# A change to a kernel

A Trainium2 kernel in raw Bass. Each change is traced through the code before it is run; then its result is given, and at the end why.

## The inputs

From the reference program:

~~~python
D_MODEL = 1024
BATCH = 1
SEQ = 1024
DEPTH = 1
ML_H = 4
ML_HD = D_MODEL // 8
ML_W = ML_H * ML_HD
ML_CONV = 4
ML_CHUNK = 64
ATT_H = 8
ATT_KV = 2
ATT_HD = 64
ATT_W = ATT_H * ATT_HD
WINDOW = 128
ATT_BLOCK = WINDOW
ROPE_THETA = 10000.0
MIX_W = ML_W + ATT_W
IN_COLS = 4 * ML_W + 2 * ML_H + ATT_W + 2 * ATT_KV * ATT_HD
D_FF = 2816
FFN_CONV = 3
N_MOD = 6
RMS_EPS = 1e-6
HEAD_DIM = 64
N_Q_HEADS = 8
N_KV_HEADS = 2
Q_PER_KV = N_Q_HEADS // N_KV_HEADS
ATTN_WIDTH = N_Q_HEADS * HEAD_DIM
KV_WIDTH = N_KV_HEADS * HEAD_DIM
ROPE_PAIRS = HEAD_DIM // 4
Q_BLOCK = 128
POOL_WINDOWS = (2, 4, 8, 16)
N_POOL_GROUPS = len(POOL_WINDOWS)
POOL_WIDTH = D_MODEL - ATTN_WIDTH
POOL_GROUP_DIM = POOL_WIDTH // N_POOL_GROUPS
MIX_WIDTH = ATTN_WIDTH + POOL_WIDTH
IN_WIDTH = ATTN_WIDTH + 2 * KV_WIDTH + POOL_WIDTH
D_FF_2 = ((8 * D_MODEL // 3 + 255) // 256) * 256
GRID_W = 64
EPS = 1e-6
_drawn_inputs = setup_inputs
def setup_inputs(seed=0):
    out = dict(first_inputs(seed))
    for name, value in second_inputs(seed + 1).items():
        if name != "x":
            out[name + "_2"] = value
    return out
def setup_inputs(seed=0):
    import zlib
    import numpy as np
    out = dict(_drawn_inputs(seed))
    spreads = {}
    factors = {'pre_mix_g': 3.751,
     'ml_conv_b': 8.0,
     'ml_i_b': 200.0,
     'ml_norm_g': 7.46,
     'attn_sinks': 8.0,
     'attn_norm_g': 4.042,
     'post_mix_g': 3.787,
     'pre_ffn_g': 2.773,
     'ffn_conv_b': 6.994,
     'post_ffn_g': 3.962,
     'norm1_g_2': 2.774,
     'q_norm_g_2': 8.0,
     'k_norm_g_2': 8.0,
     'pool_b_2': 6.442,
     'pool_scale_2': 3.127,
     'norm2_g_2': 7.709}
    for name, (base, spread) in spreads.items():
        noise = np.random.default_rng([zlib.crc32(name.encode()), seed]).standard_normal(out[name].shape)
        drawn = base * np.exp(spread * noise) if base else spread * noise
        out[name] = __import__('jax').numpy.asarray(drawn.astype(out[name].dtype))
    for name, factor in factors.items():
        out[name] = (out[name] * factor).astype(out[name].dtype)
    return out
~~~

## The kernel

This version passes the check below. Parts that the changes do not touch are left out, as marked.

~~~python
import math
from contextlib import ExitStack
import concourse.bass as bass
from concourse import mybir
F32 = mybir.dt.float32
F32R = mybir.dt.float32r
ALU = mybir.AluOpType
ACT = mybir.ActivationFunctionType
AX = mybir.AxisListType
P = 128
D = 1024
T = 1024
DK = D // P
NB = T // P
HALF = 512
FF = 2816
FT = FF // P
ML_H = 4
ML_W = ML_H * P
GATE_COL = 4 * ML_W
# ... lines 21 to 30 left out
N_FF = 3 * FT
# ... lines 32 to 69 left out
        self.eng, self.sem, self.n, self.box = eng, sem, start[0], start
# ... lines 71 to 80 left out
def block_kernel(nc, a, out):
    ctx = ExitStack()
    with ctx:
        def sb(name, shape, dt=F32):
            return ctx.enter_context(nc.sbuf_tensor(name, shape, dt))
        sems, cleared = {}, []
        def sem(name):
            if name not in sems:
                sems[name] = cleared.pop() if cleared else ctx.enter_context(nc.semaphore(name))
            return sems[name]
# ... lines 91 to 97 left out
        identF = sb("identF", [P, P])
# ... lines 99 to 102 left out
        causal = sb("causal", [P, P])
# ... lines 104 to 109 left out
        with nc.sbuf_tensor("row_hi", [P, RING * D], F32) as row_hi:
            pass
        whi = sb("whi", [P, RING, D], F32R)
        with nc.sbuf_tensor("row_lo", [P, RING * D], F32) as row_lo:
            pass
        wlo = sb("wlo", [P, RING, D], F32R)
        with nc.sbuf_tensor("chunk_work", [P, DK * T], F32) as chunk_work:
            pass
        hhi = sb("hhi", [P, DK, T], F32R)
        with nc.sbuf_tensor("lead_work", [P, DK * T], F32) as lead_work:
# ... lines 120 to 125 left out
        with nc.sbuf_tensor("arena_lead", [P, (FREE_KB - 32 - ATT_KB) * 256], F32), \
             nc.sbuf_tensor("query_operand", [P, ATT_KB * 256], F32R) as att_r, \
             nc.sbuf_tensor("hid_hi", [P, 4, T], F32R) as hidhi, \
             nc.sbuf_tensor("hid_lo", [P, 4, T], F32R) as hidlo:
            pass
        arena = sb("arena", [P, FREE_KB * 256])
        def ar(kb, *shape):
            n = 1
            for s in shape:
                n *= s
            v = arena[:, kb * 256:kb * 256 + n]
            if len(shape) == 2:
                return v.rearrange("p (a b) -> p a b", b=shape[1])
            return v
        ps = [ctx.enter_context(nc.psum_tensor(f"ps{i}", [P, T], F32)) for i in range(4)]
        up, down = ps[0:2], ps[2:4]
# ... lines 142 to 144 left out
        q_parts = nc.dram_tensor("query_parts", (P, NB, 4, 2, P), F32, kind="Internal").ap()
# ... lines 146 to 149 left out
        s_dve, s_pool = sem("dve_step"), sem("pool_step")
# ... lines 151 to 189 left out
        def ff_source(w, base, wg, wv, v0, wd):
            r = w.off - base
            if r < 4:
                kind, pair = r, 0
            elif r >= N_FF - 2:
                kind, pair = 4 + r - (N_FF - 2), FT - 2
            else:
                g, kind = (r - 4) // 6, (r - 4) % 6
# ... lines 198 to 302 left out
        par_turned, par_copied, c_done = sem("params_turned"), sem("params_copied"), sem("c_turned")
        x_turned, x_copied, x_squared, x_summed = sem("x_turned"), sem("x_copied"), sem("x_squared"), sem("x_summed")
        squares, x_sums = lead_work[:, :].rearrange("p (k t) -> p k t", t=T), up[0][:, :]
# ... lines 306 to 325 left out
        class Norm:
# ... lines 327 to 346 left out
            def act(self, act):
# ... lines 348 to 357 left out
                for k in range(DK):
                    act.wait_ge(self.scaled, last * DK + k + 1)
                    if self.shift is None:
                        ins = nc.scalar.activation(hhi[:, k, :], cbuf[:, k % 2, :], ACT.Copy)
                    else:
                        ins = nc.scalar.activation(hhi[:, k, :], cbuf[:, k % 2, :], ACT.Identity, bias=self.shift(k))
# ... lines 364 to 373 left out
            def dve(self, dve):
                src, y, last = self.src, self.y, self.rounds - 1
# ... lines 376 to 389 left out
                for k in range(DK + 1):
# ... lines 391 to 396 left out
                    if k >= 1:
                        j = k - 1
                        dve.wait_ge(self.op_hi, j + 1)
                        if self.shift is None:
                            ins = nc.vector.tensor_tensor(hlo[:, j, :], cbuf[:, j % 2, :],
                                                          hhi[:, j, :].bitcast(F32), ALU.subtract)
                        else:
                            ins = nc.vector.scalar_tensor_tensor(
# ... lines 405 to 410 left out
        with nc.Block("setup") as block:
            @block.gpsimd
            def _(pool):
# ... lines 414 to 436 left out
            def _(sp):
# ... lines 438 to 458 left out
                for g in range(2):
                    src = a["w_in"][0].rearrange("(k p) c -> p k c", p=P)[:, :, GATE_COL + 4 * g:GATE_COL + 4 * g + 4]
# ... lines 461 to 464 left out
            def _(pe):
# ... lines 466 to 502 left out
            def _(act):
# ... lines 504 to 509 left out
                for name, k in PAR_ROWS:
                    if not name.startswith("pad"):
                        src = srcs[name] if name in srcs else a[name].rearrange("a (j p) -> (a j) p", p=P)
# ... lines 513 to 533 left out
            def _(dve):
# ... lines 535 to 562 left out
        class HalfNorm:
# ... lines 564 to 596 left out
            def square(self, act, r, k, h, src):
# ... lines 598 to 602 left out
                nc.scalar.activation(cbuf[:, self.slot(r, k), tok], src[:, tok], ACT.Square).then_inc(self.squared[r], 1)
# ... lines 604 to 620 left out
            def rstd(self, r, h):
                return self.sums(0, h) if r < self.rounds - 1 else cbuf[:, 2, half(h)]
            def act_rstd(self, act, r, h):
# ... lines 624 to 627 left out
                act.wait_ge(self.log_done, self.logs)
# ... lines 629 to 646 left out
            def dve_operands(self, dve, h, ks):
                tok, n0 = half(h), h * DK
                for k in ks:
                    if k == 0:
                        dve.wait_ge(self.rstd_done[-1], h + 1)
                    if k < DK:
                        if k >= 2:
                            dve.wait_ge(self.op_lo, n0 + k - 1)
                        nc.vector.scalar_tensor_tensor(out=cbuf[:, k % 2, tok], in0=self.src[:, k, tok], scalar=self.gain(k),
                                                       in1=self.rstd(self.rounds - 1, h), op0=ALU.mult,
                                                       op1=ALU.mult).then_inc(self.scaled, 1)
                    if k >= 1:
                        j = k - 1
                        dve.wait_ge(self.op_hi, n0 + j + 1)
                        if self.shift is None:
                            ins = nc.vector.tensor_tensor(hlo[:, j, tok], cbuf[:, j % 2, tok],
                                                          hhi[:, j, tok].bitcast(F32), ALU.subtract)
                        else:
                            ins = nc.vector.scalar_tensor_tensor(
                                out=hlo[:, j, tok], in0=cbuf[:, j % 2, tok], scalar=self.shift(j),
                                in1=hhi[:, j, tok].bitcast(F32), op0=ALU.add, op1=ALU.subtract)
                        ins.then_inc(self.op_lo, 1)
            def act_operands(self, act, h, ks):
                tok = half(h)
                for k in ks:
                    act.wait_ge(self.scaled, h * DK + k + 1)
                    if self.shift is None:
                        ins = nc.scalar.activation(hhi[:, k, tok], cbuf[:, k % 2, tok], ACT.Copy)
                    else:
                        ins = nc.scalar.activation(hhi[:, k, tok], cbuf[:, k % 2, tok], ACT.Identity, bias=self.shift(k))
                    ins.then_inc(self.op_hi, 1)
            def park(self, sp):
                for h in range(2):
                    sp.wait_ge(self.x_sum, (h + 1) * DK)
                    sp.dma_start(x_park[:, :, half(h)], self.src[:, :, half(h)]).then_inc(self.parked, 16)
            def pe_quad(self, pe, w, early=None):
# ... lines 683 to 687 left out
                for h in range(2):
                    tok = half(h)
                    for k in range(DK):
# ... lines 691 to 695 left out
                        for t in range(2):
                            s, o = (w + t) % RING, quad[t][:, tok]
                            ws = slice(k * P, (k + 1) * P)
# ... lines 699 to 714 left out
        qk, vt = ar(0, DK, T), ar(32, ML_H, T)
        hml = qk[:, 0:ML_H, :]
        cos_1, sin_1, turned_sin = ar(48, T), ar(52, T), ar(56, T)
        late_row = [ar(48 + 4 * i, D) for i in range(3)]
        late_acc = [ar(60, D), ar(64, D)]
# ... lines 720 to 723 left out
        row_z, row_i, row_a, row_w, row_m, row_c = (
            arena[0:ML_H, kb * 256:kb * 256 + T] for kb in (32, 36, 40, 44, 60, 64))
        col_space = gateF[:, :, :].rearrange("p a b -> p (a b)")
        cols = col_space[:, 0:P].rearrange("p (a c h) -> p a c h", a=4, h=ML_H)
# ... lines 728 to 733 stand in the diff
        tables_in, raw_copied, rotated, rope_step = (sem("rope1_" + x) for x in ("tables", "copied", "rotated", "steps"))
        query_hi, query_lo = sem("query_hi"), sem("query_lo")
        hi_stored = [sem("query_hi_stored0"), sem("query_hi_stored1")]
        query_hi_of = [ar(16, T).bitcast(F32R), ar(20, T).bitcast(F32R)]
# ... lines 738 to 741 left out
        gate_sum, gate_row, rows_stored = sem("gate_sum"), sem("gate_rows"), sem("gate_rows_stored")
        g_dve, g_act, g_pe = sem("gates_vector"), sem("gates_scalar"), sem("gates_turned")
# ... lines 744 to 755 left out
        def in_sp(sp):
# ... lines 757 to 759 left out
            for t in range(4, N_IN + 4):
# ... lines 761 to 768 left out
                if t == N_IN + 2:
                    sp.wait_ge(rows_stored, 16)
                    sp.wait_ge(late_reduced, 6 - ADA_FIRST)
                    for c in range(0, NB, 2):
# ... lines 773 to 778 stand in the diff
            for hf in range(2):
                tok = slice(hf * HALF, (hf + 1) * HALF)
                for k in range(DK):
# ... lines 782 to 786 left out
            def rotate(n):
# ... lines 788 to 791 left out
                for hf in range(2):
                    tok = slice(hf * HALF, (hf + 1) * HALF)
                    mm = nc.tensor.matmul(down[0][:, tok], rotA[:, :], cbuf[:, t % 4, tok], start=True, stop=True)
                mm.then_inc(rotated, 1)
            for t in range(2, N_IN):
                pe.wait_ge(up_free, t + 1)
                product(pe, up[t % 2], At(t))
                if 2 <= t <= 6:
                    rotate(t - 2)
                if t == 6:
                    pe.wait_ge(g_act, 5)
                    for i, row in enumerate((row_i, row_z, row_w, row_m)):
                        for c in range(NB):
                            at = (i * NB + c) * ML_H
                            nc.tensor.transpose(gates_out[:, at:at + ML_H], row[:, c * P:(c + 1) * P],
                                                identF[0:ML_H, 0:ML_H])
                    for h in range(ML_H):
                        mm = nc.tensor.matmul(gates_out[:, P + h * NB:P + (h + 1) * NB], selF[:, h, :],
                                              chunks(row_w)[:, :, P - 1], start=True, stop=True)
# ... lines 811 to 816 left out
        def in_act(act):
            norm_mix.act(act)
            act.wait_ge(gate_loaded, 32)
            nc.scalar.activation(gateR[:, 0, :, :], gateF[:, :, :], ACT.Copy).then_inc(gate_hi, 1)
            for t in range(2):
                split_hi(act, At(t + AHEAD))
            for t in range(N_IN):
                if t >= 2:
                    split_hi(act, At(t + AHEAD))
                if 4 <= t < 8:
# ... lines 827 to 831 left out
                    nc.scalar.activation(query_hi_of[n % 2], cbuf[:, (t - 2) % 4, :], ACT.Copy).then_inc(query_hi, 1)
                multiplied(act, At(t))
                c, acc, kind = cbuf[:, t % 4, :], up[t % 2][:, :], kind_of(t)
                if kind == "qkv":
                    if t >= 4:
                        act.wait_ge(spilled[t % 4], 16)
                    nc.scalar.activation(c, acc, ACT.Copy).then_inc(up_free, 1)
                    act.wait_ge(up_free, t + 3)
                    act.sem_inc(raw_copied, 1)
                elif kind == "conv":
# ... lines 842 to 847 left out
                                         bias=par_col("ml_conv_b", t - 6)).then_inc(tap, 1)
                    act.wait_ge(up_free, t + 3)
                    nc.scalar.activation(qk[:, t - 6, :], c, ACT.Silu).then_inc(conv, 1)
# ... lines 851 to 856 stand in the diff
                    act.wait_ge(conv, 8)
                    nc.scalar.activation(c, acc, ACT.Sigmoid).then_inc(up_free, 1)
# ... lines 859 to 864 left out
                if t == 2:
                    act.wait_ge(g_dve, 4)
                    nc.scalar.activation(row_a, row_a, ACT.Exp, scale=-1.0).then_inc(g_act, 1)
                    act.wait_ge(g_act, 1)
                    nc.scalar.activation(row_a, row_a, ACT.Ln, bias=onesF[0:ML_H, 0:1]).then_inc(g_act, 1)
                if t == 5:
                    act.wait_ge(g_dve, 12)
                    nc.scalar.activation(row_w, row_w, ACT.Exp).then_inc(g_act, 1)
                    nc.scalar.activation(row_z, row_z, ACT.Exp).then_inc(g_act, 1)
                    nc.scalar.activation(row_m, row_m, ACT.Exp, scale=-1.0).then_inc(g_act, 1)
        def in_dve(dve):
            n = [0]
            def link(ins):
                ins.then_inc(g_dve, 1)
# ... lines 879 to 901 left out
            def gates_scans():
                dve.wait_ge(g_act, 2)
# ... lines 904 to 922 left out
            for t in range(N_IN):
# ... lines 924 to 942 left out
                if t == 7:
                    dve.wait_ge(g_pe, 1)
                    nc.vector.tensor_copy(cols[:, :, :, :].rearrange("p a c h -> p (a c h)"),
                                          gates_out[:, 0:P])
                    nc.vector.tensor_copy(decay[:, :, :].rearrange("p h c -> p (h c)"),
                                          gates_out[:, P:P + ML_H * NB]).then_inc(g_dve, 1)
# ... lines 949 to 963 left out
        def in_pool(pool):
# ... lines 965 to 970 left out
            def query(n):
                t = n + 2
                c, hi = cbuf[:, t % 4, :], query_hi_of[n % 2]
                pool.wait_ge(query_hi, n + 1)
                nc.gpsimd.tensor_tensor(c.bitcast(F32R), c, hi.bitcast(F32), ALU.subtract).then_inc(query_lo, 1)
                store_query(pool, n, 0, hi.bitcast(F32), hi_stored[n % 2])
                pool.wait_ge(query_lo, n + 1)
                store_query(pool, n, 1, c, spilled[t % 4])
# ... lines 979 to 986 stand in the diff
        n_up[0] += N_IN
        def heads(v, width=P):
            return v.rearrange("p (h t) -> p h t", t=width)
        VA = P + 1
        work_at = [0]
        def work(*shape):
            n, at = math.prod(shape), work_at[0]
# ... lines 994 to 1008 stand in the diff
        rows_in = [sem(f"chunk_rows{i}") for i in range(NB // 2)]
        c_scaled_by = sem("chunk_scale")
        gate_in, kv_in = [sem("chunk_gates0"), sem("chunk_gates1")], [sem("chunk_key_in"), sem("chunk_value_in")]
# ... lines 1012 to 1020 stand in the diff
            for i in (2, 3):
                sp.wait_ge(spilled[i], 48)
                sp.dma_start(cbuf[:, i, :], spill[:, i + 2, :]).then_inc(kv_in[i - 2], 16)
            for i in range(2):
                sp.wait_ge(spilled[i], 64)
            sp.wait_ge(used, N_IN)
# ... lines 1027 to 1037 stand in the diff
                    pool.wait_ge(c_update, c - 1)
                nc.gpsimd.tensor_tensor(value_w[c % 2], value_tok[c % 2],
                                        cols[:, 1, c, :].unsqueeze(2).to_broadcast([P, ML_H, VA]),
                                        ALU.mult).then_inc(c_values, 1)
            def gains_of(c):
                pool.wait_ge(gate_in[c % 2], 16 * (c // 2 + 1))
                nc.gpsimd.tensor_tensor(gate_tok[c % 2], gate_tok[c % 2],
                                        par_col("ml_norm_g", 0, 4).unsqueeze(2).to_broadcast([P, ML_H, P]),
                                        ALU.mult).then_inc(c_gain, 1)
            pool.wait_ge(g_dve, 13)
# ... lines 1048 to 1073 stand in the diff
                w = weights_[c % 2]
                for h in range(ML_H):
# ... lines 1076 to 1085 stand in the diff
                act.wait_ge(c_var, 2 * c + 2)
                nc.scalar.activation(v, v, ACT.Ln, bias=eps, scale=1.0 / P).then_inc(c_log, 1)
                act.wait_ge(c_log, c + 1)
                nc.scalar.activation(v, v, ACT.Exp, scale=-0.5).then_inc(c_rstd, 1)
# ... lines 1090 to 1095 left out
            for c in range(NB):
                if c + 1 < NB:
                    exponentials(c + 1)
                if 2 <= c < 6:
                    keys.act_key(act, (c - 2) // 2, c % 2)
# ... lines 1101 to 1103 left out
                rstd(c)
        def chunk_pe(pe, keys):
            def turn(c):
# ... lines 1107 to 1109 left out
                for h in range(ML_H):
                    nc.tensor.transpose(ps_k[:, h, :], qk[:, 4 + h, tok(c)], identF[:, :])
                    nc.tensor.transpose(ps_v[:, h, :], vt[:, h, tok(c)], identF[:, :])
                    mm = nc.tensor.matmul(ps_s[:, h, :], qk[:, 4 + h, tok(c)], qk[:, h, tok(c)], start=True, stop=True)
                mm.then_inc(c_turned, 1)
            def update(c):
# ... lines 1116 to 1146 stand in the diff
            pe.wait_ge(g_dve, 13)
            pe.wait_ge(up_free, N_IN)
            turn(0)
            turn(1)
            pe.wait_ge(up_free, N_IN + 2)
            update(0)
            for c in range(NB):
# ... lines 1154 to 1160 stand in the diff
            pe.wait_ge(kv_in[1], 16)
# ... lines 1162 to 1245 stand in the diff
            scale(NB - 1)
            gated(NB - 1)
        cos_t, sin_t = ar(40, T), ar(44, T)
        gflat = gateR[:, :, :, :].rearrange("p i a b -> p (i a b)")
        hflat, lflat = hhi[:, :, :].rearrange("p k t -> p (k t)"), hlo[:, :, :].rearrange("p k t -> p (k t)")
        def attention(name, full, stage, ka, va):
# ... lines 1252 to 1254 left out
            ptile = ML_H * P
# ... lines 1256 to 1277 left out
            names = ["keys", "klo", "zeros", "vturned", "vhi", "vlo", "scores", "stat", "neg_max", "exp", "recip", "scaled",
                     "turned", "p_hi", "p_lo", "pv", "out"]
            names += ["out_copy"] if full else ["sum", "band", "sinks", "sink_arg"]
            S = {x: sem(f"{name}_{x}") for x in names}
            sink_neg, sink_pos = down[1][:, HALF:HALF + 8], down[1][:, HALF + 8:HALF + 16]
            class Keys:
                def act_key(self, act, g, r):
                    nc.scalar.activation(khh[64 * r:64 * r + 64, g, pad:kn], ka[64 * g:64 * g + 64, :],
                                         ACT.Copy).then_inc(S["keys"], 1)
# ... lines 1287 to 1291 left out
                def act_values(self, act):
                    act.wait_ge(S["vturned"], 1)
                    nc.scalar.activation(vall[:, pad // P:, :, 64:128], self.turned(), ACT.Copy).then_inc(S["vhi"], 1)
# ... lines 1295 to 1297 left out
                def pool_key(self, pool, g):
                    pool.wait_ge(S["keys"], 2 * g + 2)
                    nc.gpsimd.tensor_tensor(klo[0:64, g, pad:kn], ka[64 * g:64 * g + 64, :],
                                            khh[64 * g:64 * g + 64, g, pad:kn].bitcast(F32), ALU.subtract).then_inc(S["klo"], 1)
                    pool.wait_ge(S["klo"], g + 1)
# ... lines 1303 to 1306 left out
                def dve_keys(self, dve, g):
                    dve.wait_ge(S["keys"], 2 * g + 2)
# ... lines 1309 to 1319 left out
            ps_t = down[0]
# ... lines 1321 to 1364 left out
            parts = 4 if full else 1
            q_in = [[sem(f"{name}_queries{j}_{b}") for b in range(2)] for j in range(parts)]
            first_block = At(0)
            with nc.Block(name) as block:
                @block.sync
                def _(sp):
                    def fetch(n):
                        q = qsts[n.off % 2].rearrange("p j s t -> p (j s t)").bitcast(F32)
                        w = 1024 // parts
                        src = q_parts[:, bass.ds(n.val(), 1), :, :, :].rearrange("p n j s t -> p (n j s t)")
# ... lines 1375 to 1377 left out
                        for j in range(parts):
                            if full and n.off == 0 and n.i is None:
                                lead.sp_query(sp, j)
                            sp.dma_start(q[:, j * w:(j + 1) * w], src[:, j * w:(j + 1) * w]).then_inc(q_in[j][n.off % 2], 16)
# ... lines 1382 to 1387 left out
                def _(act):
                    def exponentials(n, e):
# ... lines 1390 to 1393 left out
                        if full:
                            nc.scalar.activation(prob[sl], up[sl][:, :], ACT.Exp, scale=SC, bias=st[:, sl, 4:5],
                                                 accum_out=st[:, sl, 8:9]).then_inc(S["exp"], 1)
                        else:
                            for r in range(4):
                                nc.scalar.activation(prob[sl][:, r * wk:(r + 1) * wk], up[sl][:, r * wk:(r + 1) * wk],
                                                     ACT.Exp, scale=SC, bias=st[:, sl, 4 + r:5 + r],
                                                     accum_out=st[:, sl, 8 + r:9 + r])
# ... lines 1402 to 1428 left out
                    def take_out(n, gr, g):
                        act.wait_ge(S["pv"], gr.val(add=1))
                        for half in range(2):
                            o_ = ps_o[side(gr)][0:64, :].rearrange("p (j s t) -> p j s t", s=2, t=P)[:, :, half, :]
                            ins = nc.scalar.activation(qa[64 * half:64 * half + 64, 2 * g:2 * g + 2, tokens(n)], o_,
# ... lines 1434 to 1441 left out
                def _(pool):
# ... lines 1443 to 1467 left out
                def _(pe):
                    def scores(n, e, first=False):
# ... lines 1470 to 1482 left out
                        else:
                            mask = 0 if n.off == 0 and n.i is None else 1
                            keys = bass.ds(n.val(P), 2 * P)
# ... lines 1486 to 1497 left out
                    def turn(n, e):
                        u, sl = unit(n, e), e % 2
                        pe.wait_ge(S["scaled"], u.val(add=1))
                        for h in range(2):
                            ge(pe, S["p_lo"], At(2 * u.off + h, u.i, 2 * u.per), -1)
                            for k in range(4):
                                src = prob[sl][:, (4 * h + k) * P:(4 * h + k + 1) * P] if full else \
# ... lines 1505 to 1508 left out
                    def values(gr, g, last, keys=range(nkc)):
                        if keys[0] == 0:
                            pe.wait_ge(S["p_lo"], last.val(2, 2))
                            ge(pe, S["out"], gr, -1 if full else 0)
                        if not full:
                            pe.wait_ge(S["band"], gr.half(1, 1))
                        o_ = ps_o[side(gr)]
                        for k in keys:
                            if full:
                                v = vall[:, k, g, :]
                                nc.tensor.matmul(o_, v, pths[g][:, k, :], start=(k == 0), stop=False,
                                                 skip_group_check=True)
                                mm = nc.tensor.matmul(o_[0:64, :], v[:, 64:128], ptls[g][:, k, :], start=False,
                                                      stop=(k == nkc - 1), skip_group_check=True)
                            else:
                                v = vband[(gr.off // 2) % 2][:, (2 * k + g) * P:(2 * k + g + 1) * P]
                                v_lo, v_hi = v[:, 0:64], v[:, 64:128]
                                nc.tensor.matmul(o_[0:64, :], v_hi, pths[g][:, k, :], start=(k == 0), stop=False)
                                nc.tensor.matmul(o_[0:64, :], v_lo, pths[g][:, k, :], start=False, stop=False)
                                mm = nc.tensor.matmul(o_[0:64, :], v_hi, ptls[g][:, k, :], start=False,
                                                      stop=(k == nkc - 1))
                        if keys[-1] == nkc - 1:
                            mm.then_inc(S["pv"], 1)
# ... lines 1532 to 1561 left out
                def _(dve):
# ... lines 1563 to 1596 left out
                    def outputs(n, gr, g):
                        dve.wait_ge(S["out_copy"], gr.val(add=1))
                        for half in range(2):
                            o_ = ps_o[side(gr)][0:64, :].rearrange("p (j s t) -> p j s t", s=2, t=P)[:, :, half, :]
                            t_ = otmp[0:64, :].rearrange("p (j s t) -> p j s t", s=2, t=P)[:, :, half, :]
                            ins = nc.vector.tensor_tensor(qa[64 * half:64 * half + 64, 2 * g:2 * g + 2, tokens(n)],
                                                          o_, t_, ALU.add)
                        ins.then_inc(S["out"], 1)
# ... lines 1605 to 1614 left out
                    def body(n, more):
# ... lines 1616 to 1624 left out
                            if gr is not None and full:
                                outputs(n if e >= units else n + (-1), gr, 1 - e // units)
                        if not more and full:
# ... lines 1628 to 1634 stand in the diff
            def __init__(self, keys):
                self.keys = keys
            def sp(self, sp):
                in_sp(sp)
                chunk_sp(sp)
            def act(self, act):
                in_act(act)
                chunk_act(act, self.keys)
                self.keys.act_values(act)
                act.wait_ge(c_done, NB)
                for i in range(2):
                    act.wait_ge(spilled[i], 64)
            def pool(self, pool):
                in_pool(pool)
                chunk_pool(pool, self.keys)
                pool.wait_ge(c_done, NB)
# ... lines 1651 to 1657 stand in the diff
                in_dve(dve)
                chunk_dve(dve, self.keys)
                dve.wait_ge(c_done, NB)
            def dve_second(self, dve):
                self.keys.dve_values(dve)
        attention("attn", False, FirstLead, cbuf[:, 2, :], cbuf[:, 3, :])
        class Mix:
            def __init__(self):
                self.squared, self.summed, self.log_done, self.rstd_done = (
                    sem("mix_" + x) for x in ("squares", "sums", "logs", "rstd"))
# ... lines 1668 to 1671 left out
            def act(self, act):
                def hi(j):
                    nc.scalar.activation(hhi[:, j, :], self.tile(j), ACT.Copy).then_inc(self.op_hi, 1)
# ... lines 1675 to 1677 left out
                for j in range(4):
                    nc.scalar.activation(cbuf[:, j, :], self.tile(4 + j), ACT.Square).then_inc(self.squared, 1)
# ... lines 1680 to 1746 left out
        class OutFirst(OutProjection):
# ... lines 1748 to 1751 left out
            def act(self, act):
                norm, base = self.norm, self.base
                self.lead.act(act)
                for t in range(4):
# ... lines 1756 to 1758 left out
                    self.take(act, t, 0, up[t % 2]).then_inc(up_free, 1)
# ... lines 1760 to 1823 left out
        def feed_forward(name, base, y, conv_gelu, lead, norm, tail=None, next_w=None, finish=None):
# ... lines 1825 to 2006 left out
            def act_program(act):
# ... lines 2008 to 2051 left out
                def tail_operands():
                    nc.scalar.preload_act_table_set(LN_EXP)
                    act.wait_ge(F["plo"], FT)
                    def squares(h, k):
# ... lines 2056 to 2315 left out
        tables, squared, summed, logs, roots, normed, turned, stepped, q_hi, q_lo, passed = (
            sem("rope2_" + x) for x in ("tables", "squares", "sums", "logs", "rstd", "normed", "rotated", "steps",
                                        "hi", "lo", "passed"))
# ... lines 2319 to 2695 left out
~~~

## The check

Each version is built for the chip and then run in the instruction-level simulator with its race detector on. The run must end, and the outputs must be finite and agree with the reference within bounds. A version can fail by a data race, a semaphore race, a deadlock, NaN or inf, wrong values, a read of memory that it has not written, or a refusal by the build. The simulator fills memory that was never written with NaN and refuses most reads of bytes that still belong to an earlier tile.

## Change 1, to the kernel above

~~~diff
--- before.py
+++ after.py
@@ -728,6 +728,8 @@
         decay = col_space[:, P:P + ML_H * NB].rearrange("p (h c) -> p h c", c=NB)
         m0 = small[0:ML_H, 44:52]
         rows_dram = nc.dram_tensor("gate_rows", (ML_H, T), F32, kind="Internal").ap()
+        gains_dram = nc.dram_tensor("gain_rows", (ML_H, T), F32, kind="Internal").ap()
+        gains_stored = sem("gain_rows_stored")
         KEY_SCALE = math.log(float(P) ** -0.5)
         tap, conv, conv_step = sem("ml_tap"), sem("ml_conv"), sem("ml_conv_step")
         spilled = [sem(f"spilled{i}") for i in range(4)]
@@ -773,6 +775,9 @@
                         two = slice(c * P, (c + 2) * P)
                         sp.dma_start(row_bc[:, :, two], rows_dram[:, two].partition_broadcast(P))\
                           .then_inc(rows_in[c // 2], 16)
+                    sp.wait_ge(gains_stored, 16)
+                    for c in range(3):
+                        gain_load(sp, c)
         def in_pe(pe):
             norm_mix.pe_pair(pe, 0, 0)
             pe.wait_ge(gate_hi, 2)
@@ -851,6 +856,7 @@
                 elif kind == "v":
                     if t == 14:
                         act.wait_ge(rows_stored, 16)
+                        act.wait_ge(gains_stored, 16)
                         act.wait_ge(g_pe, 1)
                     nc.scalar.activation(vt[:, t - 14, :], acc, ACT.Copy).then_inc(up_free, 1)
                 else:
@@ -979,8 +985,11 @@
             query(0)
             pool.wait_ge(g_dve, 8)
             pool.dma_start(rows_dram, row_a).then_inc(rows_stored, 16)
-            for n in range(1, 4):
-                query(n)
+            query(1)
+            query(2)
+            pool.wait_ge(g_act, 4)
+            pool.dma_start(gains_dram, row_w).then_inc(gains_stored, 16)
+            query(3)
             for t in range(18, N_IN):
                 pool.wait_ge(up_free, t + 3)
                 pool.dma_start(spill[:, t - 18, :], cbuf[:, t % 4, :]).then_inc(spilled[t % 4], 16)
@@ -994,15 +1003,27 @@
             work_at[0] += n
             v = chunk_work[:, at:at + n]
             return v.rearrange("p (a b) -> p a b", b=shape[1]) if len(shape) == 2 else v
-        weights_, key_tok, gate_tok = ([work(ML_H, P) for _ in range(2)] for _ in range(3))
-        value_tok, value_w, numer = ([work(ML_H, VA) for _ in range(2)] for _ in range(3))
-        state, squares_c = work(ML_H, VA), work(ML_H, P)
-        stats = [[work(ML_H) for _ in range(6)] for _ in range(2)]
+        weights_, key_tok, gate_tok, scaled = ([work(ML_H, P) for _ in range(2)] for _ in range(4))
+        value_tok, value_w, state = ([work(ML_H, VA) for _ in range(2)] for _ in range(3))
+        last_head = [work(VA) for _ in range(2)]
+        squares_c = work(ML_H, P)
+        stats = [[work(ML_H) for _ in range(3)] for _ in range(2)]
+        gained = [lead_work[:, 6912 + 512 * i:7424 + 512 * i].rearrange("p (h t) -> p h t", t=P) for i in range(2)]
+        gain_rows = [ar(64 + 2 * i, ML_H, P) for i in range(3)]
         row_bc = ar(48, ML_H, T)
-        ps_heads = [up[h // 2][:, (h % 2) * HALF:(h % 2) * HALF + 3 * VA].rearrange("p (a b) -> p a b", b=VA)
-                    for h in range(ML_H)]
+        THREE = 3 * VA
+        ps_main = [up[0][:, i * HALF:i * HALF + THREE].rearrange("p (h b) -> p h b", b=VA) for i in range(2)]
+        ps_update = up[1][:, 0:THREE].rearrange("p (h b) -> p h b", b=VA)
+        ps_last, ps_last_update = up[1][:, HALF:HALF + VA], up[1][:, HALF + VA:HALF + 2 * VA]
         ps_k, ps_v = heads(down[0][:, 0:512]), heads(down[0][:, 512:1024])
         ps_s, ps_t = heads(down[1][:, 0:512]), heads(down[1][:, 512:1024])
+        def main_of(c, h):
+            return ps_main[c % 2][:, h, :] if h < 3 else ps_last
+        def update_of(h):
+            return ps_update[:, h, :] if h < 3 else ps_last_update
+        gains_in = [sem(f"chunk_gain_rows{i}") for i in range(3)]
+        def gain_load(sp, c):
+            sp.dma_start(gain_rows[c % 3], gains_dram[:, c * P:(c + 1) * P].partition_broadcast(P)).then_inc(gains_in[c % 3], 16)
         qa = ar(16, 4, T)
         ka, va = ar(32, T), ar(36, T)
         kvq = ar(16, 6, T)
@@ -1012,9 +1033,9 @@
         c_turned, c_tokens, c_arg, c_exp, c_weights, c_values, c_gain = (
             sem("chunk_" + x) for x in ("turned", "tokens", "exponents", "exps", "weights", "values", "gains"))
         c_main, c_update, c_out = (sem("chunk_" + x) for x in ("outputs", "update", "out_turned"))
-        c_state, c_zero, c_num, c_den, c_sq, c_var, c_log, c_rstd, c_scaled, c_done = (
-            sem("chunk_" + x) for x in ("state", "zero", "numerators", "den", "squares", "var", "logs", "rstd", "scaled",
-                                        "done"))
+        c_state, c_zero, c_last, c_den, c_sq, c_var, c_log, c_rstd, c_scaled, c_done, c_gained = (
+            sem("chunk_" + x) for x in ("state", "ones", "last_head", "den", "squares", "var", "logs", "rstd", "scaled",
+                                        "done", "gained"))
         def tok(c):
             return slice(c * P, (c + 1) * P)
         def chunk_sp(sp):
@@ -1027,11 +1048,23 @@
             for b in range(2):
                 sp.dma_start(gate_tok[b], spill[:, 0:4, tok(b)]).then_inc(gate_in[b], 16)
             for c in range(2, NB):
+                if c + 1 < NB:
+                    sp.wait_ge(c_gained, c - 1)
+                    gain_load(sp, c + 1)
                 sp.wait_ge(c_done, c - 1)
                 sp.dma_start(gate_tok[c % 2], spill[:, 0:4, tok(c)]).then_inc(gate_in[c % 2], 16)
             for i in range(2):
                 sp.wait_ge(hi_stored[i], 64)
         def chunk_pool(pool, keys):
+            def exponents(c):
+                pool.wait_ge(rows_in[c // 2], 16)
+                if c >= 2:
+                    pool.wait_ge(c_main, c - 1)
+                nc.gpsimd.tensor_tensor(weights_[c % 2], row_bc[:, :, tok(c)],
+                                        causal[:, :].unsqueeze(1).to_broadcast([P, ML_H, P]), ALU.add).then_inc(c_arg, 1)
+            def gained_queries(c):
+                pool.wait_ge(gains_in[c % 3], 16 * (c // 3 + 1))
+                nc.gpsimd.tensor_tensor(gained[c % 2], qk[:, 0:ML_H, tok(c)], gain_rows[c % 3], ALU.mult).then_inc(c_gained, 1)
             def values(c):
                 pool.wait_ge(c_tokens, c + 1)
                 if c >= 2:
@@ -1048,26 +1081,34 @@
             multiplied(pool, At(N_IN - 1))
             nc.gpsimd.memset(value_tok[0][:, :, P:VA], 1.0)
             nc.gpsimd.memset(value_tok[1][:, :, P:VA], 1.0).then_inc(c_zero, 1)
-            pool.wait_ge(c_zero, 2)
+            exponents(0)
+            exponents(1)
+            pool.wait_ge(c_zero, 1)
             values(0)
+            gained_queries(0)
+            gained_queries(1)
             gains_of(0)
             values(1)
             gains_of(1)
             pool.wait_ge(c_gain, 2)
             keys.pool_zeros(pool)
             for c in range(2, NB):
-                values(c)
-                if c >= NB - 2:
-                    pool.wait_ge(c_values, c + 1)
-                    keys.pool_key(pool, c - NB + 2)
+                exponents(c)
+                gained_queries(c)
+                if c < NB - 1:
+                    values(c)
                 gains_of(c)
+            pool.wait_ge(c_gain, NB)
+            for g in range(2):
+                keys.pool_key(pool, g)
         def chunk_act(act, keys):
             def tokens(c):
                 act.wait_ge(c_turned, c + 1)
                 if c >= 2:
                     act.wait_ge(c_update, c - 1)
                     act.wait_ge(c_main, c - 1)
-                nc.scalar.activation(key_tok[c % 2], ps_k, ACT.Copy)
+                if c < NB - 1:
+                    nc.scalar.activation(key_tok[c % 2], ps_k, ACT.Copy)
                 nc.scalar.activation(value_tok[c % 2][:, :, 0:P], ps_v, ACT.Copy).then_inc(c_tokens, 1)
             def exponentials(c):
                 act.wait_ge(c_arg, c + 1)
@@ -1076,10 +1117,10 @@
                     ins = nc.scalar.activation(w[:, h, :], w[:, h, :], ACT.Exp, bias=cols[:, 0, c, h:h + 1])
                 ins.then_inc(c_exp, 1)
             def squares_of(c):
-                act.wait_ge(c_num, c + 1)
+                act.wait_ge(c_den, 5 * c + 4)
                 for h in range(ML_H):
-                    ins = nc.scalar.activation(squares_c[:, h, :], numer[c % 2][:, h, 0:P], ACT.Square,
-                                               accum_out=stats[c % 2][1][:, h:h + 1])
+                    src = main_of(c, h)[:, 0:P] if h < 3 else last_head[c % 2][:, 0:P]
+                    ins = nc.scalar.activation(squares_c[:, h, :], src, ACT.Square, accum_out=stats[c % 2][1][:, h:h + 1])
                 ins.then_inc(c_sq, 1)
             def rstd(c):
                 v = stats[c % 2][2]
@@ -1116,31 +1157,35 @@
                 pe.wait_ge(c_tokens, c + 1)
                 pe.wait_ge(c_values, c + 1)
                 if c:
-                    pe.wait_ge(c_num, c)
+                    pe.wait_ge(c_state, c)
+                    pe.wait_ge(c_last, c)
                 for h in range(ML_H):
-                    mm = nc.tensor.matmul(ps_heads[h][:, 2, :], key_tok[c % 2][:, h, :], value_w[c % 2][:, h, :],
+                    mm = nc.tensor.matmul(update_of(h), key_tok[c % 2][:, h, :], value_w[c % 2][:, h, :],
                                           start=True, stop=True)
                 mm.then_inc(c_update, 1)
             def outputs(c):
-                if c:
-                    pe.wait_ge(c_state, c)
-                    pe.wait_ge(c_num, c)
-                else:
-                    pe.wait_ge(c_zero, 2)
-                for h in range(ML_H):
-                    nc.tensor.matmul(ps_heads[h][:, 1, :], qk[:, h, tok(c)], state[:, h, :], start=True, stop=True)
                 pe.wait_ge(c_weights, c + 1)
                 pe.wait_ge(c_tokens, c + 1)
+                pe.wait_ge(c_zero, 1)
+                if c:
+                    pe.wait_ge(c_gained, c + 1)
+                    pe.wait_ge(c_state, c)
+                    pe.wait_ge(c_last, c)
+                if c >= 2:
+                    pe.wait_ge(c_scaled, c - 1)
                 for h in range(ML_H):
-                    mm = nc.tensor.matmul(ps_heads[h][:, 0, :], weights_[c % 2][:, h, :], value_tok[c % 2][:, h, :],
-                                          start=True, stop=True)
+                    mm = nc.tensor.matmul(main_of(c, h), weights_[c % 2][:, h, :], value_tok[c % 2][:, h, :],
+                                          start=True, stop=(c == 0))
+                    if c:
+                        mm = nc.tensor.matmul(main_of(c, h), gained[c % 2][:, h, :], state[c % 2][:, h, :],
+                                              start=False, stop=True)
                 mm.then_inc(c_main, 1)
             def turn_back(c):
                 pe.wait_ge(c_scaled, c + 1)
                 if c:
                     pe.wait_ge(c_done, c)
                 for h in range(ML_H):
-                    mm = nc.tensor.transpose(ps_t[:, h, :], numer[c % 2][:, h, 0:P], identF[:, :])
+                    mm = nc.tensor.transpose(ps_t[:, h, :], scaled[c % 2][:, h, :], identF[:, :])
                 mm.then_inc(c_out, 1)
             pe.wait_ge(conv, 8)
             pe.wait_ge(late_done, 6 - ADA_FIRST)
@@ -1154,7 +1199,7 @@
                 outputs(c)
                 if c + 2 < NB:
                     turn(c + 2)
-                if c + 1 < NB:
+                if c + 1 < NB - 1:
                     update(c + 1)
                 if c:
                     turn_back(c - 1)
@@ -1162,84 +1207,72 @@
             keys.pe(pe)
             return lambda: turn_back(NB - 1)
         def chunk_dve(dve, keys):
-            def exponents(c):
-                dve.wait_ge(rows_in[c // 2], 16)
-                if c >= 2:
-                    dve.wait_ge(c_main, c - 1)
-                nc.vector.tensor_tensor(weights_[c % 2], row_bc[:, :, tok(c)],
-                                        causal[:, :].unsqueeze(1).to_broadcast([P, ML_H, P]), ALU.add).then_inc(c_arg, 1)
             def weigh(c):
                 dve.wait_ge(c_exp, c + 1)
                 dve.wait_ge(c_turned, c + 1)
                 nc.vector.tensor_tensor(weights_[c % 2], weights_[c % 2], ps_s, ALU.mult).then_inc(c_weights, 1)
+            def last_of(c):
+                dve.wait_ge(c_main, c + 1)
+                nc.vector.tensor_copy(last_head[c % 2], ps_last).then_inc(c_last, 1)
             def new_state(c):
+                old, new = state[c % 2], state[(c + 1) % 2]
                 dve.wait_ge(c_update, c + 1)
-                dve.wait_ge(c_main, c + 1)
-                if c:
+                if c == 0:
+                    nc.vector.tensor_copy(new[:, 0:3, :], ps_update)
+                    ins = nc.vector.tensor_copy(new[:, 3, :], ps_last_update)
+                else:
                     dve.wait_ge(c_state, c)
-                for h in range(ML_H):
-                    ins = nc.vector.scalar_tensor_tensor(out=state[:, h, :], in0=state[:, h, :],
-                                                         scalar=decay[:, h, c:c + 1], in1=ps_heads[h][:, 2, :],
-                                                         op0=ALU.mult, op1=ALU.add)
+                    for h in range(ML_H):
+                        ins = nc.vector.scalar_tensor_tensor(out=new[:, h, :], in0=old[:, h, :],
+                                                             scalar=decay[:, h, c:c + 1], in1=update_of(h),
+                                                             op0=ALU.mult, op1=ALU.add)
                 ins.then_inc(c_state, 1)
-            def numerators(c):
-                n = numer[c % 2]
-                dve.wait_ge(c_main, c + 1)
-                if c >= 2:
-                    dve.wait_ge(c_out, c - 1)
-                for i in range(2):
-                    nc.vector.tensor_copy(n[:, 2 * i:2 * i + 2, :],
-                                          up[i].rearrange("p (a b) -> p a b", b=HALF)[:, :, 0:VA]).then_inc(c_den, 1)
-                for h in range(ML_H):
-                    dve.wait_ge(c_den, 5 * c + h // 2 + 1)
-                    ins = nc.vector.scalar_tensor_tensor(out=n[:, h, :], in0=ps_heads[h][:, 1, :],
-                                                         scalar=cols[:, 2, c, h:h + 1], in1=n[:, h, :],
-                                                         op0=ALU.mult, op1=ALU.add)
-                ins.then_inc(c_num, 1)
             def denominators(c):
-                n, r = numer[c % 2], stats[c % 2][0]
-                d = n[:, :, P]
-                dve.wait_ge(c_num, c + 1)
-                nc.vector.scalar_tensor_tensor(out=r, in0=d, scalar=-1.0, in1=d, op0=ALU.mult,
-                                               op1=ALU.max).then_inc(c_den, 1)
-                dve.wait_ge(c_den, 5 * c + 3)
-                nc.vector.tensor_tensor(r, r, cols[:, 3, c, :], ALU.max).then_inc(c_den, 1)
+                r, low = stats[c % 2][0], cols[:, 3, c, :]
+                parts = ((slice(0, 3), ps_main[c % 2][:, :, P]), (slice(3, 4), last_head[c % 2][:, P:VA]))
+                dve.wait_ge(c_last, c + 1)
+                for hs, d in parts:
+                    nc.vector.tensor_tensor(r[:, hs], d, low[:, hs], ALU.max).then_inc(c_den, 1)
+                for i, (hs, d) in enumerate(parts):
+                    dve.wait_ge(c_den, 5 * c + i + 1)
+                    nc.vector.scalar_tensor_tensor(out=r[:, hs], in0=d, scalar=-1.0, in1=r[:, hs], op0=ALU.mult,
+                                                   op1=ALU.max).then_inc(c_den, 1)
                 dve.wait_ge(c_den, 5 * c + 4)
                 nc.vector.reciprocal(r, r).then_inc(c_den, 1)
             def variance(c):
-                r, q, v = stats[c % 2][0:3]
+                r, q, v = stats[c % 2]
                 dve.wait_ge(c_den, 5 * c + 5)
                 dve.wait_ge(c_sq, c + 1)
                 nc.vector.tensor_tensor(v, q, r, ALU.mult).then_inc(c_var, 1)
                 dve.wait_ge(c_var, 2 * c + 1)
                 nc.vector.tensor_tensor(v, v, r, ALU.mult).then_inc(c_var, 1)
             def scale(c):
-                n, r, v = numer[c % 2][:, :, 0:P], stats[c % 2][0], stats[c % 2][2]
+                r, v = stats[c % 2][0], stats[c % 2][2]
                 dve.wait_ge(c_rstd, c + 1)
+                if c >= 2:
+                    dve.wait_ge(c_out, c - 1)
                 nc.vector.tensor_tensor(v, v, r, ALU.mult).then_inc(c_scaled_by, 1)
                 dve.wait_ge(c_scaled_by, c + 1)
-                nc.vector.tensor_tensor(n, n, v.unsqueeze(2).to_broadcast([P, ML_H, P]), ALU.mult)\
+                nc.vector.tensor_tensor(scaled[c % 2][:, 0:3, :], ps_main[c % 2][:, :, 0:P],
+                                        v[:, 0:3].unsqueeze(2).to_broadcast([P, 3, P]), ALU.mult)
+                nc.vector.tensor_scalar(scaled[c % 2][:, 3, :], last_head[c % 2][:, 0:P], v[:, 3:4], None, ALU.mult)\
                   .then_inc(c_scaled, 1)
             def gated(c):
                 dve.wait_ge(c_out, c + 1)
                 dve.wait_ge(c_gain, c + 1)
                 nc.vector.tensor_tensor(hml[:, :, tok(c)], ps_t, gate_tok[c % 2], ALU.mult).then_inc(c_done, 1)
             multiplied(dve, At(N_IN - 1))
-            nc.vector.memset(state, 0.0).then_inc(c_zero, 1)
             keys.dve_pads(dve)
-            exponents(0)
-            exponents(1)
             weigh(0)
             for c in range(NB):
                 if c + 1 < NB:
                     weigh(c + 1)
-                new_state(c)
-                numerators(c)
+                last_of(c)
                 denominators(c)
+                if c + 1 < NB:
+                    new_state(c)
                 if c:
                     scale(c - 1)
-                if c + 2 < NB:
-                    exponents(c + 2)
                 variance(c)
                 if c:
                     gated(c - 1)
@@ -1628,7 +1661,7 @@
                             outputs(n, group(n, per_n - 1), 1)
                     query_blocks(dve, ahead, body)
         lasting = ("weights_loaded0", "weights_loaded1", "weights_hi", "weights_lo", "tiles_multiplied", "up_free",
-                   "dve_step", "spilled0", "spilled1", "spilled2", "spilled3", "gate_rows_stored",
+                   "dve_step", "spilled0", "spilled1", "spilled2", "spilled3", "gate_rows_stored", "gain_rows_stored",
                    "query_hi_stored0", "query_hi_stored1")
         used_up = [n for n in sems if n not in lasting]
         class FirstLead:
@@ -1651,7 +1684,7 @@
             def pe(self, pe):
                 in_pe(pe)
                 self.last_turn = chunk_pe(pe, self.keys)
-                pe.wait_ge(c_num, NB)
+                pe.wait_ge(c_scaled, NB)
             def pe_second(self, pe):
                 self.last_turn()
             def dve(self, dve):
~~~

### Trace

1. Inventory, in diff order.
 - New DRAM `gains_dram` and semaphore `gains_stored`.
 - `in_sp` loads three gain chunks.
 - ACT waits on `gains_stored` before `vt`.
 - `in_pool` stores `row_w`.
 - The work layout drops `numer`, adds `scaled`, `last_head` and a doubled `state`. `gained` goes in `lead_work`, `gain_rows` in arena KB 64-70.
 - PSUM is remapped: `ps_main` on the two banks of `up[0]`, `ps_update` and `ps_last` on those of `up[1]`.
 - `c_num` goes; `c_last` and `c_gained` come.
 - `chunk_sp` loads later gains. `exponents` moves to Pool, `pool_key` after the loop.
 - PE accumulates both products. DVE denominators, state and scale are rewritten.
 - `lasting` gains a name, and the PE lead ends on `c_scaled`.

2. Gain source. `cols` index 2 came from `row_w`, so the stored row is the right factor. `g_act` counts 1, 2 at t=2, then 3 (`row_w`), 4, 5 at t=5. `pool.wait_ge(g_act, 4)` therefore follows the Exp of `row_w`. Could it block `query(2)`'s partners? `query_hi` for n=2 is issued by ACT at t=6, after the t=5 Exps, so the wait adds no cycle. `vt` spans KB 32-48 and would overwrite `row_w` (44-48); `act.wait_ge(gains_stored, 16)` at t=14 prevents that.

3. Space. Work floats: 4·2·512 = 4096; 3·2·516 = 3096; 258; 512; 24. The sum is 7986 of 8192. `gained` ends at 6912+1024 = 7936 of 8192. PSUM: 387 of 512 columns in three banks, 258 in the fourth.

4. Gain slots. Chunks 0, 1, 2 load in `in_sp` after `gains_stored`. At c=2 SP waits `c_gained` 1 and loads 3 into slot 0; at c=6 it waits 5 and loads 7 into slot 1, last read for chunk 4. `gains_in` totals are 48, 48, 32 and Pool waits `16 * (c // 3 + 1)`: chunk 5 waits 32, chunks 6 and 7 wait 48. No two loads in flight share a semaphore.

5. Does KB 64-70 hold live data at that load? `row_c` (64-68) belongs to the gate scans, and `gains_stored` follows `g_dve` 12 through ACT. `late_acc[1]` (64-68) is behind `late_reduced, 6 - ADA_FIRST`, the same wait that frees `late_acc[0]` for `row_bc`. KB 68-70, the arena size and the attention tiles' addresses are left out. SP's later `c_done` 6 does not cover the read for chunk 7, so an overlap with the query tiles would matter; the printed lines show none.

6. `gained`. Pool first passes `multiplied(pool, At(N_IN - 1))`, so PE is done with hlo and hhi. `qk` reaches Pool through ACT's `wait_ge(conv, 8)`, `up_free` and PE. For c≥2, `exponents(c)` waits `c_main` c-1 just before, freeing `weights_[c % 2]` and, for c≥3, `gained[c % 2]`; at c=2 `pool.wait_ge(c_gain, 2)` covers Pool's own earlier write of `gained[0]`. `gated(0)` overwrites `qk` chunk 0 although outputs(0) does not wait on `c_gained`: `c_out` 1 comes after outputs(1), which waited `c_gained` 2.

7. `c_zero` falls from 2 to 1. The state memset is gone, but c=0 never reads `state`: `new_state(0)` copies the update into `state[1]`, and outputs(1) reads `state[1]` under `c_state` 1. Pool's second memset carries the one increment, met by both waits of 1.

8. Accumulation bits. Per head: weights matmul `start=True, stop=(c == 0)`, then the gained matmul `start=False`. The next head's start clears the bank's bits, but the previous head is finished. The Trainium skill's PSUM page says first_mm clears bits and not data, so `ps_last_update` survives the start in its bank. Each result row is gain·q·state plus the weighted values, as before, normaliser column included.

9. Bank conflicts. `ps_last` and `ps_last_update` share a bank. outputs(c) waits `c_state` c and `c_last` c; update(c+1) waits `c_state` c+1 and `c_last` c+1. new_state(c) follows `last_of(c)`, which waits `c_main` c+1, so outputs(c) is not still writing. ACT squares read `ps_main[c % 2]` only after `c_den` 5c+4, when all four denominator reads are complete. scale(c-1) beside squares(c) uses the other bank. outputs(c) at c≥2 waits `c_scaled` c-1, after scale(c-2).

10. Double buffers on DVE. new_state(c) writes `state[(c+1)%2]`, last read on PE by outputs(c-1), behind `c_main` c+1, and on DVE by new_state(c-1), behind `c_state` c. `last_head[c%2]` is rewritten after `c_main` c+1, which includes `c_scaled` c-1 and hence squares(c-2). `scaled[c%2]` waits `c_out` c-1. Denominators count 2+2+1 = 5 and compute max(d, low), then max(-d, ·), equal to max(|d|, low). Each instruction has one PSUM tensor input.

11. Deadlock, middle trip c=3. Pool: exponents(3) needs `c_main` 2; gained; values(3) needs `c_tokens` 4 and `c_update` 2; gains_of(3) needs `c_done` 2, from gated(1) in DVE trip 2. That needs turn_back(1) in PE trip 2, behind update(3), which needs values(3), issued before gains_of(3). weigh(4) in DVE trip 3 needs exponents(4), after gains_of(3). No cycle.

12. Last trip. Updates run 0..6, values 0..6, new_state 0..6. outputs(7) needs `c_state` 7, `c_last` 7 and `c_gained` 8, all reached. scale(7) needs `c_out` 6, from turn_back(5) in PE trip 6, so PE's final `c_scaled` 8 completes. tokens(7) skips only the key copy, which nothing reads.

13. `pool_key` after `c_gain` 8: gains_of(7) needs gated(5), and `S["keys"]` comes from ACT trips 2..5. `chunk_dve` calls no key step inside its loop. `act_key` writes `khh` while `gained` is live; its address is left out. With `kn` = 1152, three key/value tiles of 2304 floats make 6912, exactly where `gained` starts, which is consistent with disjoint tiles.

14. Weighing: every printed reuse carries a wait. The riskiest new access is the shared bank of `ps_last` and `ps_last_update`, closed by the `c_state` and `c_last` waits in `update` and `outputs`. The residual risk is the unseen arena use at KB 64-70, where a race would be the likely form. The forecast is a pass.

Verdict before the run: it passes the check (chance of passing: 75 in 100).

### Result

The version passed the check.

## Why change 1 passed

A near version failed with a semaphore race:

~~~text
SemaphoreRace: Pool (I-4183) drains, which waits for semaphore $156  to reach 16, the software DGE's count for the DMAs it queued on it, but the semaphore is at 0 after being decremented or cleared by Pool (I-1466) without a dma_reset: on hardware Pool is still waiting (dma_reset the semaphore before clearing it).
~~~

From that version to this one:

~~~diff
--- before.py
+++ after.py
@@ -1662,5 +1662,5 @@
                     query_blocks(dve, ahead, body)
         lasting = ("weights_loaded0", "weights_loaded1", "weights_hi", "weights_lo", "tiles_multiplied", "up_free",
-                   "dve_step", "spilled0", "spilled1", "spilled2", "spilled3", "gate_rows_stored",
+                   "dve_step", "spilled0", "spilled1", "spilled2", "spilled3", "gate_rows_stored", "gain_rows_stored",
                    "query_hi_stored0", "query_hi_stored1")
         used_up = [n for n in sems if n not in lasting]
~~~

The change adds one more Pool-queue DMA: `pool.dma_start(gains_dram, row_w).then_inc(gains_stored, 16)`. One place where it could have broken is outside the chunk loop, in the bookkeeping: `used_up = [n for n in sems if n not in lasting]` collects every semaphore not named in `lasting`. The name `"gain_rows_stored"` in `lasting` keeps the new one out of that list.

The near version lacks only that name. Its run reports that Pool (I-1466) decremented or cleared $156 without a dma_reset, and that a later Pool drain (I-4183) still expects the software DGE's count of 16. $156 is likely `gains_stored`: the message does not name it, but one name is the whole difference and the count 16 is that single store. The code that clears `used_up` is left out.

The rule comes from the message: a semaphore counting software-DGE DMAs must not be cleared without a dma_reset while a later Pool drain compares against that count. The printed code follows it: `gate_rows_stored`, the four `spilled` names and the two `query_hi_stored` names, all incremented by Pool stores, were already in `lasting`.

Waiting for the store does not help. `gains_stored` had been waited to 16 by SP and ACT in both versions. Behaviour on a chip was not run.

The trace in hindsight. The outcome was right, but the line the near version tests was never traced: step 1 lists "`lasting` gains a name" and no later step asks why. Steps 8, 9 and 11, on PSUM order and deadlock, hold against the printed lines.

Step 10 is false in "Each instruction has one PSUM tensor input": the count is at most one, since `reciprocal(r, r)` and the `last_head` denominators have none.

Step 5 leaves KB 64-70 open and step 13 guesses "three key/value tiles of 2304 floats"; both rested on left-out lines. The pass settles those doubts for the simulator only. Step 14 names the `ps_last` bank as riskiest; its waits are sound.

To carry over. When a change adds a DMA on the Pool queue with its own semaphore, check whether the kernel later clears or reuses semaphores by list, and that the new one is exempt like the other Pool-DMA semaphores; a wait that saw its full count is not enough.
